# A change to a kernel

A Trainium2 kernel in Tile for eight cores. Each change is traced through the code before it is run; then its result is given, and at the end why.

## The inputs

From the reference program:

~~~python
D_MODEL = 1024
BATCH = 1
SEQ = 1024
DEPTH = 2
CHUNK = 64
ROPE_THETA = 10000.0
NORM_EPS = 1e-6
M_HEADS = 4
M_DQK = 64
M_DV = 128
CONV_K = 4
S_QHEADS = 8
S_KVHEADS = 2
S_HD = 64
S_WINDOW = 128
C_HEADS = 8
C_Q_LORA = 384
C_KV_LORA = 256
C_NOPE = 128
C_ROPE = 64
C_DV = 128
Q_BLOCK = 128
M_QK_W = M_HEADS * M_DQK
M_V_W = M_HEADS * M_DV
S_Q_W = S_QHEADS * S_HD
S_KV_W = S_KVHEADS * S_HD
MIX_EVEN = M_V_W + S_Q_W
MIX_ODD = C_HEADS * C_DV
EVEN_WIDTHS = (M_QK_W, M_QK_W, M_V_W, M_V_W, 2 * M_HEADS, S_Q_W, S_KV_W, S_KV_W, MIX_EVEN)
E_IN = sum(EVEN_WIDTHS)
ODD_WIDTHS = (C_Q_LORA, C_KV_LORA, C_ROPE, MIX_ODD)
O_IN = sum(ODD_WIDTHS)
N_EVEN = (DEPTH + 1) // 2
N_ODD = DEPTH // 2
kernel_name = "hybrid_mlstm_swa_mla_stream"
_drawn_inputs = setup_float32
def setup_float32(seed: int = 0) -> dict:
    key = jax.random.key(0)
    ks = jax.random.split(key, 20)
    nrm = jax.random.normal
    D = D_MODEL
    f_bias = 3.0 + 0.5 * nrm(ks[6], (N_EVEN, M_HEADS))
    i_bias = 0.1 * nrm(ks[7], (N_EVEN, M_HEADS))
    return {
        'x': nrm(ks[0], (BATCH, SEQ, D)),
        'c': nrm(ks[1], (BATCH, D)),
        'ada_w': nrm(ks[2], (DEPTH, D, 3 * D)) * D ** -0.5,
        'ada_b': 0.02 * nrm(ks[3], (DEPTH, 3 * D)),
        'norm_g': 1.0 + 0.1 * nrm(ks[4], (DEPTH, D)),
        'e_w_in': nrm(ks[5], (N_EVEN, D, E_IN)) * D ** -0.5,
        'e_conv_w': nrm(ks[8], (N_EVEN, CONV_K, 2 * M_QK_W)) * CONV_K ** -0.5,
        'e_gate_b': jnp.concatenate([i_bias, f_bias], axis=-1),
        'e_head_g': 1.0 + 0.1 * nrm(ks[9], (N_EVEN, M_V_W)),
        'e_sinks': 0.5 * nrm(ks[10], (N_EVEN, S_QHEADS)),
        'e_w_out': nrm(ks[11], (N_EVEN, MIX_EVEN, D)) * MIX_EVEN ** -0.5,
        'o_w_in': nrm(ks[12], (N_ODD, D, O_IN)) * D ** -0.5,
        'o_q_g': 1.0 + 0.1 * nrm(ks[13], (N_ODD, C_Q_LORA)),
        'o_kv_g': 1.0 + 0.1 * nrm(ks[14], (N_ODD, C_KV_LORA)),
        'o_w_uq': nrm(ks[15], (N_ODD, C_Q_LORA, C_HEADS * (C_NOPE + C_ROPE))) * C_Q_LORA ** -0.5,
        'o_w_ukv': nrm(ks[16], (N_ODD, C_KV_LORA, C_HEADS * (C_NOPE + C_DV))) * C_KV_LORA ** -0.5,
        'o_w_out': nrm(ks[17], (N_ODD, MIX_ODD, D)) * MIX_ODD ** -0.5,
        'final_g': 1.0 + 0.1 * nrm(ks[18], (D,)),
    }
def setup_float32(seed=0):
    import zlib
    import numpy as np
    out = dict(_drawn_inputs(seed))
    spreads = {}
    factors = {'ada_b': 2.777, 'e_head_g': 2.852, 'e_sinks': 8.0, 'o_q_g': 8.0}
    for name, (base, spread) in spreads.items():
        noise = np.random.default_rng([zlib.crc32(name.encode()), seed]).standard_normal(out[name].shape)
        drawn = base * np.exp(spread * noise) if base else spread * noise
        out[name] = __import__('jax').numpy.asarray(drawn.astype(out[name].dtype))
    for name, factor in factors.items():
        out[name] = (out[name] * factor).astype(out[name].dtype)
    return out
def setup_inputs():
    return {k: jnp.asarray(v).astype(jnp.bfloat16) for k, v in setup_float32(0).items()}
~~~

## The kernel

This version passes the check below. Parts that the changes do not touch are left out, as marked.

~~~python
import numpy as np
import ml_dtypes
import concourse.bass as bass
from concourse.libnrt import PhysicalAddress, get_dma_mask_from_physical, logical_to_physical_core_id
from concourse.kernels.custom_comms.operand import DstId, remote_transfer
from concourse import mybir
from concourse.kernels.custom_comms.mesh import tile_mesh_allgather_device, tile_mesh_alltoall_device
BF = mybir.dt.bfloat16
F32 = mybir.dt.float32
ALU = mybir.AluOpType
ACT = mybir.ActivationFunctionType
AX = mybir.AxisListType
GROUPS = [list(range(8))]
EPS = 1e-6
ALL = ("core_a", "core_b", "hbm")
def input_shard_spec():
    return {
        "x": (None, ALL, None),
        "ada_w": (None, None, ALL),
        "ada_b": (None, ALL),
        "e_sinks": (None, ALL),
        "o_w_uq": (None, None, ALL),
        "o_w_ukv": (None, None, ALL),
    }
def _const_table():
    ident = np.eye(128)
    rot = np.zeros((128, 128))
    for g in range(2):
        for i in range(32):
            rot[64 * g + 32 + i, 64 * g + i] = -1.0
            rot[64 * g + i, 64 * g + 32 + i] = 1.0
    s = np.arange(128)
    mls = np.where(s[:, None] > s[None, :], 1e30, 0.0)
    mls4 = np.tile(mls, (1, 4))
    tri = np.where(s[:, None] <= s[None, :], 1.0, 0.0)
    shift = np.zeros((128, 128))
    for i in range(64):
        shift[i, 64 + i] = 1.0
    t = np.concatenate([ident, tri, rot, mls4, shift], axis=1)
    return t.astype(ml_dtypes.bfloat16)
def _mask_table():
    c = np.arange(1024) // 64
    r = np.arange(64)[:, None]
    swa = np.where((r < 16) & ((r > c) | (r < c - 1)) | (r == 16), -1e30, 0.0)
    att = np.where((r < 16) & (r > c), -1e30, 0.0)
    keys = np.concatenate([r == 16 + np.zeros((1, 64)), r == c], axis=1).astype(float)
    return np.concatenate([swa, att, keys], axis=1).astype(ml_dtypes.bfloat16)
def _sel_table():
    t = np.zeros((128, 8, 128))
    for g in range(3):
        for j in range(8):
            t[32 * g + j, j, :] = 1.0
    return t.reshape(128, 1024).astype(ml_dtypes.bfloat16)
def _rope_table():
    inv = 1.0 / (10000.0 ** (np.arange(0, 64, 2, dtype=np.float32) / 64))
    ang = np.arange(1024, dtype=np.float32)[None, :] * inv[:, None]
    cos = np.tile(np.cos(ang), (4, 1))
    sin = np.tile(np.sin(ang), (4, 1))
    return np.concatenate([cos, sin], axis=1).astype(ml_dtypes.bfloat16)
def kernel(tc, ins, outs):
    nc = tc.nc
    out = outs[0]
    V, S, T, G = nc.vector, nc.scalar, nc.tensor, nc.gpsimd
    ctab = nc.inline_tensor(_const_table(), "ctab")
    mtab = nc.inline_tensor(_mask_table(), "mtab")
    stab = nc.inline_tensor(_sel_table(), "stab")
    rtab = nc.inline_tensor(_rope_table(), "rtab")
    with (
# ... lines 69 to 74 left out
    ):
        def big(name="a"):
            return psa.tile([128, 512], F32, name=name, tag="a")
        def tpt(name="tp"):
            return pst.tile([128, 8, 128], BF, name=name, tag="tp")
        def fill(name="f"):
            return psf.tile([128, 512], F32, name=name, tag="f")
        smb = pss.tile([128, 512], F32, name="smb")
        SMC = {"pm0": 0, "pm1": 4, "bqk": 8, "pgt": 16, "pb": 32, "pbl": 40, "pul": 48, "pmp": 56, "pbc": 64, "prc": 80, "pr1": 88, "m1": 128, "m2": 264}
        def small(shape, name, tag=None):
            c = SMC[tag or name]
            n = int(np.prod(shape[1:]))
            v = smb[0:shape[0], c:c + n]
            return v.rearrange("p (a b) -> p a b", b=shape[2]) if len(shape) == 3 else v
        def after(inst, first):
            tc.add_manual_dep(inst.ins, first.ins.name, mybir.DependencyInfo(mybir.DependencyClass.Sync, mybir.DependencyReason.DATA), reason="order")
        def heat(src, n, w=256):
            ps = fill("heat")
            for _ in range(n):
                T.matmul(ps[:, 0:w], onesb[:], src, start=True, stop=True)
        warm = sb.tile([128, 2], F32, name="warm")
        V.memset(warm[:], 0.0)
        S.activation(warm[:, 1:2], warm[:, 0:1], ACT.Tanh)
        xr = sb.tile([128, 1024], BF, name="xr")
        nc.sync.dma_start(out=xr[:], in_=ins["x"][0])
        rows = sb.tile([39, 128], BF, name="rows")
        S.dma_start(out=rows[0:8, :], in_=ins["c"][0].rearrange("(k p) -> k p", p=128))
        S.dma_start(out=rows[24:30, :], in_=ins["ada_b"][:, :].rearrange("l (k p) -> (l k) p", p=128))
        idt = sb.tile([128, 256], BF, name="idt")
        nc.sync.dma_start(out=idt[:], in_=ctab[:, 0:256])
        adat = sb.tile([128, 2, 8, 384], BF, name="adat", tag="ada")
# ... lines 106 to 108 left out
        S.dma_start(out=rows[8:24, :], in_=ins["norm_g"][:, :].rearrange("l (k p) -> (l k) p", p=128))
        pid = nc.sync.partition_id()
# ... lines 111 to 113 left out
        wrs = sb.tile([128, 2, 8, 386], BF, name="wrs", tag="wrs")
        wr = wrs[:, 0]
        ws = wrs[:, 1]
        GC, VM, VS, QK, SQ = slice(0, 2), slice(2, 66), slice(66, 130), slice(130, 258), slice(258, 386)
        def wload(c0, n, off):
            return nc.sync.dma_start(out=wr[:, :, c0:c0 + n], in_=ew[:, :, bass.ds(off, n)])
        wload(0, 1, hm + 1536)
# ... lines 121 to 123 left out
        bg = []
        def later(eng, **kw):
            bg.append(eng.dma_start(**kw))
        gb = sb.tile([128, 2], BF, name="gb")
        later(nc.sync, out=gb[:, 0:1], in_=ins["e_gate_b"][0:1, bass.ds(hm, 1)].partition_broadcast(128))
        later(nc.sync, out=gb[:, 1:2], in_=ins["e_gate_b"][0:1, bass.ds(hm + 4, 1)].partition_broadcast(128))
        later(nc.sync, out=rows[35:39, 0:64], in_=ins["e_conv_w"][0][:, bass.ds(hm * 64, 64)])
        later(nc.sync, out=rows[35:39, 64:128], in_=ins["e_conv_w"][0][:, bass.ds(hm * 64 + 256, 64)])
# ... lines 132 to 135 left out
        sel = sb.tile([128, 8, 128], BF, name="sel", tag="t_sel")
        later(nc.sync, out=sel[:].rearrange("p a f -> p (a f)"), in_=stab[:, :])
        later(nc.sync, out=rows[30:33, :], in_=ins["o_q_g"][0].rearrange("(k p) -> k p", p=128))
        later(nc.sync, out=rows[33:35, :], in_=ins["o_kv_g"][0].rearrange("(k p) -> k p", p=128))
        ct = sb.tile([128, 768], BF, name="ct")
        later(nc.sync, out=ct[:], in_=ctab[:, 256:1024])
        rt = sb.tile([128, 2, 1024], BF, name="rt")
        later(nc.sync, out=rt[:], in_=rtab[:, :].rearrange("p (a f) -> p a f", a=2))
        qs = sb.tile([128, 1024], BF, name="qs", tag="t_qs")
        ks = sb.tile([128, 1088], BF, name="ks", tag="t_ks")
        G.memset(ks[0:64, 0:64], 0.0)
        later(nc.sync, out=qs[64:128, :], in_=mtab[:, 0:1024])
        later(nc.sync, out=ks[64:128, :], in_=mtab[:, 2048:3136])
        sk = sb.tile([128, 1], BF, name="sk")
        later(nc.sync, out=sk[:], in_=ins["e_sinks"][0:1, 0:1].partition_broadcast(128))
        later(nc.sync, out=ada[1], in_=adr[1])
        wo = sb.tile([128, 8, 512], BF, name="wo", tag="wo")
        wz = sb.tile([128, 8, 1024], BF, name="wz", tag="wz")
        later(nc.sync, out=wo[:], in_=ew[:, :, 1024:1536])
        hg = sb.tile([128, 512], BF, name="hg")
        later(nc.sync, out=hg[:], in_=ins["e_head_g"][0:1, :].partition_broadcast(128))
        for h in range(2):
            later(nc.sync, out=wz[:, 4 * h:4 * h + 4, :], in_=ew[:, 4 * h:4 * h + 4, 2312:3336])
        wout0 = sb.tile([128, 8, 1024], BF, name="wout0", tag="wout0")
# ... lines 160 to 162 left out
        woi = sb.tile([128, 8, 704], BF, name="woi")
# ... lines 164 to 166 left out
        wuq = sb.tile([128, 3, 192], BF, name="wuq")
        later(nc.sync, out=wuq[:], in_=ins["o_w_uq"][0].rearrange("(k p) f -> p k f", p=128))
        wukv = sb.tile([128, 2, 256], BF, name="wukv")
        later(nc.sync, out=wukv[:], in_=ins["o_w_ukv"][0].rearrange("(k p) f -> p k f", p=128))
        fg = sb.tile([128, 1024], BF, name="fg")
        later(nc.sync, out=fg[:], in_=ins["final_g"][:].unsqueeze(0).partition_broadcast(128))
        ident = idt[:, 0:128]
        rot = ct[:, 0:128]
        mmls = ct[:, 128:640]
        shf = ct[:, 640:768]
        onesf = sb.tile([128, 128], F32, name="onesf")
        G.memset(onesf[:], 1.0)
        nhalf = sb.tile([128, 4], F32, name="nhalf")
        G.memset(nhalf[:], -0.5)
        onesb = sb.tile([128, 128], BF, name="onesb")
        G.memset(onesb[:], 1.0)
        Rs = sb.tile([128, 128], BF, name="Rs")
        G.memset(Rs[:], 0.0)
        def rpow(r, n=1):
            G.tensor_tensor(r, r, nhalf[:, 0:n], ALU.pow)
        acc0 = sb.tile([128, 2], F32, name="acc0")
        junk0 = wk.tile([128, 1024], BF, name="junk0", tag="junk")
        S.activation(junk0[:, 0:512], xr[:, 0:512], ACT.Square, scale=1024 ** -0.5, accum_out=acc0[:, 0:1])
        V.tensor_tensor_reduce(junk0[:, 512:1024], xr[:, 512:1024], xr[:, 512:1024], 1.0 / 1024, 0.0, ALU.mult, ALU.add, acc0[:, 1:2])
        r0 = sb.tile([128, 1], F32, name="r0")
        V.tensor_scalar(r0[:], acc0[:, 0:1], acc0[:, 1:2], EPS, ALU.add, ALU.add)
        rpow(r0[:])
        xn = sb.tile([128, 1024], BF, name="xn", tag="t_xn")
        V.tensor_scalar(xn[:, 0:512], xr[:, 0:512], r0[:, 0:1], None, ALU.mult)
        V.tensor_scalar(xn[:, 512:1024], xr[:, 512:1024], r0[:, 0:1], None, ALU.mult)
        xnT = sb.tile([128, 8, 128], BF, name="xnT", tag="t_xnT")
        tp = tpt()
# ... lines 199 to 201 left out
        tp = tpt()
# ... lines 203 to 205 left out
        smt = sb.tile([128, 40], F32, name="smt")
        tsm = pst.tile([128, 40], BF, name="tsm", tag="tp")
        T.transpose(tsm[:, 0:8], rows[0:8, :], ident[0:8, 0:8])
        V.tensor_copy(smt[:, 0:8], tsm[:, 0:8])
        th = sb.tile([128, 8], F32, name="th")
        S.activation(th[:], smt[:, 0:8], ACT.Tanh, scale=0.5)
        cs0 = sb.tile([128, 8], F32, name="cs0")
        V.scalar_tensor_tensor(cs0[:], th[:], 1.0, smt[:, 0:8], ALU.add, ALU.mult)
        csil = sb.tile([128, 8], BF, name="csil")
        V.tensor_scalar(csil[:], cs0[:], 0.5, None, ALU.mult)
        mods = [sb.tile([128, 8, 3], F32, name=f"mod{l}") for l in range(2)]
        mod_own = sb.tile([128, 6], F32, name="mod_own")
        def gemv(l):
            pm = fill(f"pm{l}")
            for j in range(3):
                for k in range(8):
                    T.matmul(pm[:, j:j + 1], ada[l][:, k, j * 128:(j + 1) * 128], csil[:, k:k + 1], start=(k == 0), stop=(k == 7))
            return V.tensor_tensor(mod_own[:, 3 * l:3 * l + 3], pm[:, 0:3], smt[:, 24 + 3 * l:27 + 3 * l], ALU.add)
        tsm1 = pst.tile([128, 40], BF, name="tsm1", tag="tp")
# ... lines 225 to 228 left out
        def mod_a(l):
            mm = mods[l][:].rearrange("p r j -> p (r j)")
            a = sb.tile([128, 8], F32, name=f"a{l}")
            V.scalar_tensor_tensor(a[:], mm[:, 8:16], 1.0, smt[:, 8 + 8 * l:16 + 8 * l], ALU.add, ALU.mult)
            shb = sb.tile([128, 8], BF, name=f"shb{l}")
            V.tensor_copy(shb[:], mm[:, 0:8])
            return a, mm[:, 0:8], mm[:, 16:24], shb
        recs = sb.tile([128, 2, 8, 4, 128], BF, name="recs", tag="recs")
        rec = [recs[:, h] for h in range(2)]
        with tc.collective(replica_groups=GROUPS, shared_outs=[recs[:], mods[0][:]], sems=3) as cc:
            def xsend(h):
                cc.remote_dma_broadcast_einops(rec[h].rearrange("p r k f -> p r (k f)"), xnT[:, 4 * h:4 * h + 4, :].rearrange("p k f -> p (k f)"), remote_sem=cc.sems[h], repeat="R p f -> S p R f")
            xsend(0)
# ... lines 242 to 252 left out
        def shb_row(k):
            return shb0[:, k:k + 1].to_broadcast([128, 128])
# ... lines 255 to 259 left out
        gbf = sb.tile([128, 2], F32, name="gbf")
        abias = V.tensor_tensor(gbf[:], pb1[:, 0:2], gb[:], ALU.add)
        bcols = sb.tile([128, 2], F32, name="bcols")
        V.tensor_copy(bcols[:, 0:1], pb1[:, 2:3])
        identf = sb.tile([128, 128], F32, name="identf")
        G.tensor_copy(identf[:], ident)
        trif = sb.tile([128, 128], F32, name="trif")
        G.tensor_copy(trif[:], idt[:, 128:256])
        def xblk(k, b):
            return rec[k // 4][:, b, k % 4, :]
        def xhalf(k, h):
            return rec[k // 4][:, 4 * h:4 * h + 4, k % 4, :]
# ... lines 272 to 275 left out
        li = sb.tile([128, 8], F32, name="li")
        fp = sb.tile([128, 8], F32, name="fp")
        V.tensor_scalar(fp[:], pgt[:, :, 1], gbf[:, 1:2], None, ALU.add)
        V.tensor_scalar(li[:], pgt[:, :, 0], gbf[:, 0:1], None, ALU.add)
        af = sb.tile([128, 8], F32, name="af")
# ... lines 281 to 283 left out
        lf = sb.tile([128, 8], F32, name="lf")
        V.scalar_tensor_tensor(lf[:], fp[:], 0.0, af[:], ALU.min, ALU.subtract)
        xq = sb.tile([128, 1028], BF, name="xq", tag="t_xq")
# ... lines 287 to 299 left out
        tsm2 = pst.tile([128, 40], BF, name="tsm2", tag="tp")
        tr2 = T.transpose(tsm2[:, 0:39], rows[0:39, :], ident[0:39, 0:39])
        V.tensor_copy(smt[:, 30:39], tsm2[:, 30:39])
        diag = sb.tile([128, 4, 128], BF, name="diag")
# ... lines 304 to 313 left out
        brow = sb.tile([128, 128], F32, name="brow")
# ... lines 315 to 319 left out
        u = sb.tile([128, 8], F32, name="u")
        V.tensor_tensor(u[:], li[:], pb[:], ALU.subtract)
        bcol = sb.tile([128, 8], F32, name="bcol")
        V.tensor_copy(bcol[:], pb[:])
        blr = sb.tile([1, 8], F32, name="blr")
# ... lines 325 to 327 left out
        U = sb.tile([8, 128], F32, name="U")
        uT = sb.tile([8, 128], F32, name="uT")
# ... lines 330 to 333 left out
        mrow = sb.tile([1, 9], F32, name="mrow")
# ... lines 335 to 338 left out
        row2 = sb.tile([1, 16], F32, name="row2")
# ... lines 340 to 343 left out
        R = sb.tile([8, 128], F32, name="R")
        mp = sb.tile([8, 1], F32, name="mp")
# ... lines 346 to 348 left out
        R1 = sb.tile([8, 128], F32, name="R1")
# ... lines 350 to 354 left out
        bc = sb.tile([128, 16], F32, name="bc")
        V.tensor_copy(bc[:], pbc[:])
        ex = sb.tile([128, 4, 8], F32, name="ex")
# ... lines 358 to 363 left out
        qkT = sb.tile([128, 1024], BF, name="qkT", tag="t_qT")
        qT = qkT[0:64, :]
        kT = sb.tile([64, 1024], BF, name="kT", tag="t_kT")
        for h in range(2):
# ... lines 368 to 371 left out
            tq = wk.tile([128, 512], BF, name="tq", tag="tq")
# ... lines 373 to 378 left out
        krow = sb.tile([128, 8, 64], BF, name="krow")
        S.copy(krow[:], tpk[:, :, 64:128])
        def rope(src_fn, outa, outb, name, bias):
            for h in range(2):
                ps = big(name + "x")
                src_fn(ps, h)
                xs = wk.tile([128, 512], BF, name=name + "xs", tag="rxs")
                if bias is None:
                    S.copy(xs[:], ps[:])
                else:
                    S.activation(xs[:], ps[:], ACT.Identity, bias=bias)
                t1 = wk.tile([128, 512], BF, name=name + "t1", tag="rt1")
                t2 = wk.tile([128, 512], BF, name=name + "t2", tag="rt2")
                V.tensor_tensor(t2[:], xs[:], rt[:, 1, h * 512:(h + 1) * 512], ALU.mult)
                V.tensor_tensor(t1[:], xs[:], rt[:, 0, h * 512:(h + 1) * 512], ALU.mult)
                pr = big(name + "r")
                T.matmul(pr[:], rot, t2[:], start=True, stop=False)
                T.matmul(pr[:], ident, t1[:], start=False, stop=True)
                S.copy(outa[:, h * 512:(h + 1) * 512], pr[0:64, :])
                V.tensor_copy(outb[:, h * 512:(h + 1) * 512], pr[64:128, :])
        def sproj(ps, h):
            for k in range(8):
                T.matmul(ps[:].rearrange("p (r f) -> p r f", r=4), ws[:, k, SQ], xhalf(k, h), start=(k == 0), stop=(k == 7))
        rope(sproj, qs[0:64, :], ks[0:64, 64:1088], "rs", bcols[:, 1:2])
        vm1 = sb.tile([128, 8, 65], BF, name="vm1")
        G.memset(vm1[:, :, 64:65], 1.0)
        vs = sb.tile([128, 8, 64], BF, name="vs")
# ... lines 406 to 413 left out
        snd = sb.tile([128, 8, 130], BF, name="snd")
        skf = sb.tile([128, 1], F32, name="skf")
        V.tensor_copy(skf[:], sk[:])
        mx = sb.tile([128, 8], F32, name="mx")
        nmx = sb.tile([128, 8], F32, name="nmx")
        rs = sb.tile([128, 8], F32, name="rs")
        est = sb.tile([128, 8], F32, name="est")
        Ps = sb.tile([128, 8, 256], BF, name="Ps", tag="t_Ps")
# ... lines 422 to 438 left out
        D = sb.tile([128, 8, 128], BF, name="D", tag="t_D")
        PT = sb.tile([128, 8, 128], BF, name="PT", tag="t_PT")
        vw = sb.tile([128, 8, 65], BF, name="vw", tag="t_vw")
# ... lines 442 to 454 left out
        PsT = sb.tile([128, 8, 256], BF, name="PsT", tag="t_PsT")
# ... lines 456 to 473 left out
        Cf = sb.tile([64, 8, 65], F32, name="Cf", tag="t_snd_")
# ... lines 475 to 477 left out
        Cb = sb.tile([64, 8, 65], BF, name="Cb")
        S.activation(Cb[:, 0:4, :], Cf[:, 0:4, :], ACT.Copy, scale=1.0 / 32)
        S.activation(Cb[:, 4:8, :], Cf[:, 4:8, :], ACT.Copy, scale=1.0 / 32)
        num = sb.tile([128, 8, 65], F32, name="num", tag="t_num")
        hq = sb.tile([128, 8, 64], F32, name="hq", tag="t_hq")
        ssv = sb.tile([128, 8], F32, name="ssv")
# ... lines 484 to 498 left out
        dd = sb.tile([128, 8], F32, name="dd")
# ... lines 500 to 510 left out
        woiz = sb.tile([128, 8, 1024], BF, name="woiz", tag="recs")
        wout1 = sb.tile([128, 8, 1024], BF, name="wout1", tag="ada")
        oo = ins["o_w_out"][0].rearrange("(k p) f -> p k f", p=128)
        hTo = sb.tile([128, 8, 128], BF, name="hTo", tag="t_hTo")
# ... lines 515 to 519 left out
        def zo(w, c0):
            ps = fill("pz")
            for k in range(8):
                T.matmul(ps[:], hTo[:, k, :], w[:, k, c0:c0 + 512], start=(k == 0), stop=(k == 7))
            t = wk.tile([128, 512], BF, name="tz", tag="tz")
            S.activation(t[:], ps[:], ACT.Tanh, scale=0.5)
            return ps, t
        Gm = sb.tile([128, 512], BF, name="Gm")
        Gs = sb.tile([128, 512], BF, name="Gs")
        _, t = zo(wo, 0)
        g1 = sb.tile([128, 512], BF, name="g1")
        V.scalar_tensor_tensor(g1[:], t[:], 1.0, hg[:], ALU.add, ALU.mult)
        ps, t = zo(wz, 0)
        g2 = sb.tile([128, 512], BF, name="g2")
        V.scalar_tensor_tensor(g2[:], t[:], 1.0, ps[:], ALU.add, ALU.mult)
        V.tensor_tensor(Gm[:], g1[:], g2[:], ALU.mult)
        ps, t = zo(wz, 512)
        V.scalar_tensor_tensor(Gs[:], t[:], 1.0, ps[:], ALU.add, ALU.mult)
        xT = sb.tile([128, 8, 128], BF, name="xT")
        xtp = psf.tile([128, 8, 128], BF, name="xtp", tag="f")
# ... lines 540 to 542 left out
        a1, sh1, g1c, shb1 = mod_a(1)
        woia = sb.tile([128, 8, 704], BF, name="woia", tag="wrs")
# ... lines 545 to 550 left out
        shw = sb.tile([128, 704], F32, name="shw")
        for c0, n in ((0, 384), (384, 320)):
# ... lines 553 to 558 left out
        rcv = sb.tile([128, 8, 130], BF, name="rcv")
        tile_mesh_alltoall_device(tc, rcv[:], snd[:], replica_groups=GROUPS)
        rst = sb.tile([128, 4], F32, name="rst")
# ... lines 562 to 564 left out
        y = sb.tile([128, 1024], BF, name="y", tag="t_y")
        y2 = wk.tile([128, 8, 64], BF, name="y2", tag="tq")
# ... lines 567 to 572 left out
        yT = sb.tile([128, 8, 128], BF, name="yT", tag="t_yT")
        for ks_, eng in ((range(4, 8), S.copy), (range(4), V.tensor_copy)):
# ... lines 575 to 578 left out
        x1T = sb.tile([128, 8, 128], F32, name="x1T", tag="t_PsT")
        x1b = sb.tile([128, 8, 128], BF, name="x1b", tag="t_hn")
        sqb = sb.tile([128, 8, 128], BF, name="sqb", tag="t_hq")
# ... lines 582 to 598 left out
        r1 = sb.tile([128, 1], F32, name="r1")
        V.tensor_scalar(r1[:], pr1[:, 0:1], 1.0 / 1024, EPS, ALU.mult, ALU.add)
        rpow(r1[:])
        lf32 = sb.tile([128, 704], F32, name="lf32", tag="t_Ps")
        acq = [sb.tile([128, 1], F32, name=f"acq{h}") for h in range(2)]
        lat = sb.tile([128, 768], BF, name="lat", tag="t_xq")
        G.memset(lat[:, 704:768], 0.0)
        latT = sb.tile([128, 6, 128], BF, name="latT", tag="t_num")
        junk = wk.tile([128, 1024], BF, name="junk", tag="junk")
        V.scalar_tensor_tensor(lf32[:, 384:704], pl2[:, 0:320], r1[:, 0:1], shw[:, 384:704], ALU.mult, ALU.add)
        S.activation(junk[:, 0:256], lf32[:, 384:640], ACT.Square, scale=256 ** -0.5, accum_out=acq[1][:])
        S.copy(lat[:, 640:704], lf32[:, 640:704])
# ... lines 611 to 616 left out
        for h in (1, 0):
            if h:
                V.tensor_scalar(lat[:, 384:640], lf32[:, 384:640], acq[1][:], None, ALU.mult)
            else:
                lat_end = V.tensor_scalar(lat[:, 0:384], lf32[:, 0:384], acq[0][:], None, ALU.mult)
            tp = tpt("tpl")
            for k in range(3):
                T.transpose(tp[:, k, :], lat[:, (3 * h + k) * 128:(3 * h + k + 1) * 128], ident)
            V.tensor_copy(latT[:, 3 * h:3 * h + 2, :], tp[:, 0:2, :])
            S.copy(latT[:, 3 * h + 2, :], tp[:, 2, :])
        cT = sb.tile([128, 2, 8, 3, 128], BF, name="cT", tag="wz")
        with tc.collective(replica_groups=GROUPS, shared_outs=[cT[:]], sems=2) as cc:
            for h in (1, 0):
                cc.remote_dma_broadcast_einops(cT[:, h].rearrange("p r k f -> p r (k f)"), latT[:, 3 * h:3 * h + 3, :].rearrange("p k f -> p (k f)"), remote_sem=cc.sems[h], repeat="R p f -> S p R f")
            for h in (1, 0):
                cc.wait_inc(cc.sems[h], 16, acquire=[cT[:, h]])
        def cq(k, s):
            return cT[:, 0, s, k, :]
        def ckv(k, s):
            return cT[:, 1, s, k, :]
        wuqg = sb.tile([128, 3, 256], BF, name="wuqg")
        G.memset(wuqg[:, :, 192:256], 0.0)
        for k in range(3):
            w = V.tensor_scalar(wuqg[:, k, 0:192], wuq[:, k, :], smt[:, 30 + k:31 + k], None, ALU.mult)
            after(w, lat_end)
        wukvg = sb.tile([128, 2, 256], BF, name="wukvg")
        for k in range(2):
            w = V.tensor_scalar(wukvg[:, k, :], wukv[:, k, :], smt[:, 33 + k:34 + k], None, ALU.mult)
            after(w, lat_end)
        kn = sb.tile([128, 1024], BF, name="kn", tag="t_xnT")
        qn = sb.tile([128, 1024], BF, name="qn", tag="t_xn")
        vv = sb.tile([128, 8, 128], BF, name="vv", tag="t_D")
        for h in range(2):
            ps = big("pkn")
            for k in range(2):
                T.matmul(ps[:].rearrange("p (r f) -> p r f", r=4), wukvg[:, k, 0:128], ckv(k, slice(4 * h, 4 * h + 4)), start=(k == 0), stop=(k == 1))
            kni = V.tensor_copy(kn[:, h * 512:(h + 1) * 512], ps[:])
        for h in range(2):
            ps = big("pvv")
            for b in range(4):
                for k in range(2):
                    T.matmul(ps[:, b * 128:(b + 1) * 128], ckv(k, 4 * h + b), wukvg[:, k, 128:256], start=(k == 0), stop=(k == 1))
            S.copy(vv[:, 4 * h:4 * h + 4, :].rearrange("p c f -> p (c f)"), ps[:])
        qr = sb.tile([128, 1024], BF, name="qr", tag="t_qT")
        kr = sb.tile([128, 1024], BF, name="kr", tag="t_kT")
        nc.sync.dma_start(out=qr[64:128, :], in_=mtab[:, 1024:2048])
        nc.sync.dma_start(out=kr[64:128, :], in_=mtab[:, 2112:3136])
        def lproj(ps, h):
            pv = ps[:].rearrange("p (r f) -> p r f", r=4)
            T.matmul(pv, shf, cT[:, 1, 4 * h:4 * h + 4, 2, :], start=True, stop=False)
            for k in range(3):
                T.matmul(pv, wuqg[:, k, 128:256], cq(k, slice(4 * h, 4 * h + 4)), start=False, stop=(k == 2))
        rope(lproj, qr[0:64, :], kr[0:64, :], "rl", None)
        for h in range(2):
            ps = big("pqn")
            for k in range(3):
                T.matmul(ps[:].rearrange("p (r f) -> p r f", r=4), wuqg[:, k, 0:128], cq(k, slice(4 * h, 4 * h + 4)), start=(k == 0), stop=(k == 2))
            S.copy(qn[:, h * 512:(h + 1) * 512], ps[:])
        dr1 = sb.tile([128, 128], F32, name="dr1")
# ... lines 676 to 678 left out
        r1b = sb.tile([128, 128], F32, name="r1b")
        S.copy(r1b[:], pr1b[:, 0:128])
        h1T = sb.tile([128, 8, 128], BF, name="h1T", tag="t_y")
        hw = sb.tile([128, 8, 128], BF, name="hw", tag="t_snd_")
# ... lines 683 to 688 left out
        x1 = sb.tile([128, 1024], F32, name="x1", tag="wo")
        for h in range(2):
            ps = fill("px1")
            for j in range(4):
                T.transpose(ps[:, j * 128:(j + 1) * 128], x1T[:, 4 * h + j, :], identf[:])
            S.copy(x1[:, h * 512:(h + 1) * 512], ps[:])
        gb1 = sb.tile([128, 1024], BF, name="gb1")
        for h in range(2):
            ps = fill("pg")
            for k in range(4):
                dg = wk.tile([128, 128], BF, name="dg", tag="dg")
                w = V.tensor_scalar(dg[:], ident, g1c[:, 4 * h + k:4 * h + k + 1], None, ALU.mult)
                after(w, lat_end)
                T.matmul(ps[:, k * 128:(k + 1) * 128], onesb[:], dg[:], start=True, stop=True)
            S.copy(gb1[:, h * 512:(h + 1) * 512], ps[:])
# ... lines 704 to 706 left out
        fa = sb.tile([128, 4, 8, 256], BF, name="fa", tag="recs")
        for q in range(4):
            G.memset(fa[:, q], 0.0)
        SC = 192.0 ** -0.5
        snd2 = sb.tile([128, 8, 128], BF, name="snd2", tag="t_PT")
        Pns = {}
        def scores(i):
            nk = (i + 1) * 128
            qb = slice(i * 128, (i + 1) * 128)
            banks = []
            for c0 in range(0, nk, 512):
                w = min(512, nk - c0)
                ps = big("pAS")
                T.matmul(ps[:, 0:w], qn[:, qb], kn[:, c0:c0 + w], start=True, stop=False)
                T.matmul(ps[:, 0:w], qr[:, qb], kr[:, c0:c0 + w], start=False, stop=True)
                banks.append((ps, c0, w))
            mxa = wk.tile([128, 2], F32, name="mxa", tag="mxa")
            for n, (ps, c0, w) in enumerate(banks):
                V.tensor_reduce(mxa[:, n:n + 1], ps[:, 0:w], AX.X, ALU.max)
            nm = wk.tile([128, 1], F32, name="nm", tag="nm")
            if len(banks) == 2:
                V.tensor_scalar(nm[:], mxa[:, 0:1], mxa[:, 1:2], -SC, ALU.max, ALU.mult)
            else:
                V.tensor_scalar(nm[:], mxa[:, 0:1], -SC, None, ALU.mult)
            P = wk.tile([128, 1024], BF, name="P", tag="junk")
            sums = wk.tile([128, 2], F32, name="sums", tag="sums")
            for n, (ps, c0, w) in enumerate(banks):
                S.activation(P[:, c0:c0 + w], ps[:, 0:w], ACT.Exp, scale=SC, bias=nm[:, 0:1], accum_out=sums[:, n:n + 1])
            rv = wk.tile([128, 1], F32, name="rv", tag="rv")
            if len(banks) == 2:
                V.tensor_scalar(rv[:], sums[:, 0:1], sums[:, 1:2], 2.0, ALU.add, ALU.mult)
            else:
                V.tensor_scalar(rv[:], sums[:, 0:1], 2.0, None, ALU.mult)
            V.reciprocal(rv[:], rv[:])
            Pn = wk.tile([128, 1024], BF, name="Pn", tag="Pn")
            pni = V.tensor_scalar(Pn[:, 0:nk], P[:, 0:nk], rv[:, 0:1], None, ALU.mult)
            Pns[i] = (Pn, pni)
        def values(i):
            Pn = Pns[i][0]
            tp = tpt("tpP")
            for j in range(i + 1):
                T.transpose(tp[:, j, :], Pn[:, j * 128:(j + 1) * 128], ident)
            PT2 = wk.tile([128, 8, 128], BF, name="PT2", tag="PT2")
            hh = (2 * (i + 1) + 2) // 3
            V.tensor_copy(PT2[:, 0:hh, :], tp[:, 0:hh, :])
            if i + 1 > hh:
                S.copy(PT2[:, hh:i + 1, :], tp[:, hh:i + 1, :])
            po = small([128, 128], "po", "m1") if i % 2 else fill("po")[:, 0:128]
            for j in range(i + 1):
                T.matmul(po, vv[:, j, :], PT2[:, j, :], start=(j == 0), stop=(j == i))
            S.copy(snd2[:, i, :], po)
        zg = sb.tile([128, 8, 128], BF, name="zg", tag="t_hTo")
        def zgate(h, first):
            ps = fill("pz1")
            for c in range(4):
                for k in range(8):
                    w = T.matmul(ps[:, c * 128:(c + 1) * 128], woiz[:, k, (4 * h + c) * 128:(4 * h + c + 1) * 128], h1T[:, k, :], start=(k == 0), stop=(k == 7))
                    if c == 0 and k == 0:
                        after(w, first)
            t = wk.tile([128, 512], BF, name="tz1", tag="tz")
            S.activation(t[:], ps[:], ACT.Tanh, scale=0.5)
            V.scalar_tensor_tensor(zg[:, 4 * h:4 * h + 4, :].rearrange("p c f -> p (c f)"), t[:], 1.0, ps[:], ALU.add, ALU.mult)
        order = [3, 7, 6, 5, 4, 2, 1, 0]
        for n, i in enumerate(order):
# ... lines 771 to 773 left out
            if n in (2, 4):
                zgate(n // 2 - 1, Pns[order[n - 1]][1])
        values(order[-1])
        heat(snd2[:, 1:3, :].rearrange("p k f -> p (k f)"), 20)
        rcv2 = sb.tile([128, 8, 128], BF, name="rcv2", tag="t_qs")
        tile_mesh_alltoall_device(tc, rcv2[:], snd2[:], replica_groups=GROUPS)
        y1T = sb.tile([128, 8, 128], BF, name="y1T", tag="t_ks")
        for h in range(2):
            V.tensor_tensor(y1T[:, 4 * h:4 * h + 4, :], rcv2[:, 4 * h:4 * h + 4, :], zg[:, 4 * h:4 * h + 4, :], ALU.mult)
        x2 = sb.tile([128, 1024], F32, name="x2", tag="t_sel")
        acc2 = sb.tile([128, 2], F32, name="acc2")
        for h in range(2):
# ... lines 786 to 788 left out
            t = wk.tile([128, 512], F32, name="tw", tag="Pn")
            V.tensor_tensor(t[:], ps[:], gb1[:, h * 512:(h + 1) * 512], ALU.mult)
            V.tensor_tensor(x2[:, h * 512:(h + 1) * 512], t[:], x1[:, h * 512:(h + 1) * 512], ALU.add)
            junk = wk.tile([128, 1024], BF, name="junk2", tag="junk")
            S.activation(junk[:, 0:512], x2[:, h * 512:(h + 1) * 512], ACT.Square, scale=1024 ** -0.5, accum_out=acc2[:, h:h + 1])
        r2 = sb.tile([128, 1], F32, name="r2")
        V.tensor_scalar(r2[:], acc2[:, 0:1], acc2[:, 1:2], EPS, ALU.add, ALU.add)
        rpow(r2[:])
        fin = sb.tile([128, 1024], BF, name="fin", tag="t_yT")
        V.scalar_tensor_tensor(fin[:, 0:512], x2[:, 0:512], r2[:, 0:1], fg[:, 0:512], ALU.mult, ALU.mult)
        V.scalar_tensor_tensor(fin[:, 512:1024], x2[:, 512:1024], r2[:, 0:1], fg[:, 512:1024], ALU.mult, ALU.mult)
        with tc.collective(replica_groups=GROUPS, shared_outs=[fa[:]], sems=4) as cc:
            for arm in tc.SwitchCoreId([mybir.EngineType.Pool]):
# ... lines 802 to 807 left out
                if rank == 0:
                    for q in range(4):
                        cc.wait_inc(cc.sems[q], 96, acquire=[fa[:, q]])
        for q in range(4):
            [nc.sync, S][q % 2].dma_start(out=out[0].rearrange("(r p) f -> p r f", p=128)[:, :, q * 256:(q + 1) * 256], in_=fa[:, q])
~~~

## The check

Each version is built for the chip and then run in the instruction-level simulator with its race detector on. The run must end, and the outputs must be finite and agree with the reference within bounds. A version can fail by a data race, a semaphore race, a deadlock, NaN or inf, wrong values, a read of memory that it has not written, or a refusal by the build. The simulator fills memory that was never written with NaN and refuses most reads of bytes that still belong to an earlier tile. Tile gives a tile its slot at its first write; tiles of one tag take their slots in the order in which the code first writes them, while other ready work may be reordered; a deadlock over slots is found when the kernel is built. The race detector takes semaphore waits and drains, with what follows from them, as order. Queue order serves between TensorE's matmuls and transposes, except in the row-tile case below; on another engine it does not order a compute instruction's write after an earlier compute instruction's read, whatever the distance. It also counts as data races, when nothing orders them, two engines on one PSUM bank and 32-partition quadrant, reads included; two matmuls from different row tiles of one tiling mode into one bank and quadrant; and two Pool instructions in which different Q7 cores both read or both write the same 16 partitions, the cores being counted from each operand's start partition. A wait on an engine's compute instruction covers its earlier compute instructions. Most reads of SBUF or PSUM bytes last written under another tensor's name are refused, padding included.

## Change 1, to the kernel above

~~~diff
--- before.py
+++ after.py
@@ -19,7 +19,6 @@
         "ada_w": (None, None, ALL),
         "ada_b": (None, ALL),
         "e_sinks": (None, ALL),
-        "o_w_uq": (None, None, ALL),
         "o_w_ukv": (None, None, ALL),
     }
 def _const_table():
@@ -51,12 +50,18 @@
         for j in range(8):
             t[32 * g + j, j, :] = 1.0
     return t.reshape(128, 1024).astype(ml_dtypes.bfloat16)
+def _rope_angles():
+    inv = 1.0 / (10000.0 ** (np.arange(0, 64, 2, dtype=np.float32) / 64))
+    return np.arange(1024, dtype=np.float32)[None, :] * inv[:, None]
 def _rope_table():
-    inv = 1.0 / (10000.0 ** (np.arange(0, 64, 2, dtype=np.float32) / 64))
-    ang = np.arange(1024, dtype=np.float32)[None, :] * inv[:, None]
+    ang = _rope_angles()
     cos = np.tile(np.cos(ang), (4, 1))
     sin = np.tile(np.sin(ang), (4, 1))
     return np.concatenate([cos, sin], axis=1).astype(ml_dtypes.bfloat16)
+def _row_table():
+    t = _rope_angles().T
+    c, n = np.cos(t), np.sin(t)
+    return np.concatenate([c, c, -n, n], axis=1).astype(np.float32)
 def kernel(tc, ins, outs):
     nc = tc.nc
     out = outs[0]
@@ -65,6 +70,7 @@
     mtab = nc.inline_tensor(_mask_table(), "mtab")
     stab = nc.inline_tensor(_sel_table(), "stab")
     rtab = nc.inline_tensor(_rope_table(), "rtab")
+    rowt = nc.inline_tensor(_row_table(), "rowt")
     with (
         tc.sbuf_pool(name="sb", bufs=1) as sb,
         tc.sbuf_pool(name="wk", bufs=2) as wk,
@@ -164,8 +170,13 @@
         oi = ins["o_w_in"][0].rearrange("(k p) f -> p k f", p=128)
         for h in range(2):
             later(nc.sync, out=woi[:, 4 * h:4 * h + 4, :], in_=oi[:, 4 * h:4 * h + 4, 0:704])
-        wuq = sb.tile([128, 3, 192], BF, name="wuq")
-        later(nc.sync, out=wuq[:], in_=ins["o_w_uq"][0].rearrange("(k p) f -> p k f", p=128))
+        rto = sb.tile([128, 2, 128], BF, name="rto")
+        later(nc.sync, out=rto[:], in_=rtab[:, :].rearrange("p (a f) -> p a f", a=2)[:, :, bass.ds(pid * 128, 128)])
+        rro = sb.tile([128, 128], F32, name="rro")
+        later(nc.sync, out=rro[:], in_=rowt[bass.ds(pid * 128, 128), :])
+        mo = sb.tile([128, 2, 128], BF, name="mo")
+        later(nc.sync, out=mo[64:128, 0, :], in_=mtab[:, bass.ds(pid * 128 + 1024, 128)])
+        later(nc.sync, out=mo[64:128, 1, :], in_=mtab[:, bass.ds(pid * 128 + 2112, 128)])
         wukv = sb.tile([128, 2, 256], BF, name="wukv")
         later(nc.sync, out=wukv[:], in_=ins["o_w_ukv"][0].rearrange("(k p) f -> p k f", p=128))
         fg = sb.tile([128, 1024], BF, name="fg")
@@ -535,6 +546,11 @@
         V.tensor_tensor(Gm[:], g1[:], g2[:], ALU.mult)
         ps, t = zo(wz, 512)
         V.scalar_tensor_tensor(Gs[:], t[:], 1.0, ps[:], ALU.add, ALU.mult)
+        wuq = sb.tile([128, 3, 1536], BF, name="wuq", tag="wo")
+        for k in range(3):
+            uqs = ins["o_w_uq"][0][k * 128:(k + 1) * 128, :].rearrange("p (h d) -> p h d", d=192)
+            nc.sync.dma_start(out=wuq[:, k, 0:1024].rearrange("p (h d) -> p h d", d=128), in_=uqs[:, :, 0:128])
+            nc.sync.dma_start(out=wuq[:, k, 1024:1536].rearrange("p (h d) -> p h d", d=64), in_=uqs[:, :, 128:192])
         xT = sb.tile([128, 8, 128], BF, name="xT")
         xtp = psf.tile([128, 8, 128], BF, name="xtp", tag="f")
         for k in range(8):
@@ -599,79 +615,90 @@
         r1 = sb.tile([128, 1], F32, name="r1")
         V.tensor_scalar(r1[:], pr1[:, 0:1], 1.0 / 1024, EPS, ALU.mult, ALU.add)
         rpow(r1[:])
-        lf32 = sb.tile([128, 704], F32, name="lf32", tag="t_Ps")
+        lf32 = sb.tile([128, 704], F32, name="lf32", tag="t_sel")
         acq = [sb.tile([128, 1], F32, name=f"acq{h}") for h in range(2)]
-        lat = sb.tile([128, 768], BF, name="lat", tag="t_xq")
-        G.memset(lat[:, 704:768], 0.0)
-        latT = sb.tile([128, 6, 128], BF, name="latT", tag="t_num")
+        lat = sb.tile([128, 704], BF, name="lat", tag="t_xq")
+        latTk = sb.tile([128, 3, 128], BF, name="latTk", tag="t_num")
+        latTq = sb.tile([128, 3, 128], BF, name="latTq")
+        sndq = sb.tile([128, 8, 256], BF, name="sndq", tag="t_Ps")
+        G.tensor_copy(latTk[64:128, 2, :], mo[64:128, 1, :])
+        G.tensor_copy(sndq[64:128, :, 128:256], mo[64:128, 0, :].unsqueeze(1).to_broadcast([64, 8, 128]))
+        krt = sb.tile([128, 2, 64], F32, name="krt")
         junk = wk.tile([128, 1024], BF, name="junk", tag="junk")
         V.scalar_tensor_tensor(lf32[:, 384:704], pl2[:, 0:320], r1[:, 0:1], shw[:, 384:704], ALU.mult, ALU.add)
         S.activation(junk[:, 0:256], lf32[:, 384:640], ACT.Square, scale=256 ** -0.5, accum_out=acq[1][:])
-        S.copy(lat[:, 640:704], lf32[:, 640:704])
+        V.tensor_tensor(krt[:, 0, :], lf32[:, 640:704], rro[:, 0:64], ALU.mult)
+        V.tensor_tensor(krt[:, 1, 0:32], lf32[:, 672:704], rro[:, 64:96], ALU.mult)
+        V.tensor_tensor(krt[:, 1, 32:64], lf32[:, 640:672], rro[:, 96:128], ALU.mult)
+        V.tensor_tensor(lat[:, 640:704], krt[:, 0, :], krt[:, 1, :], ALU.add)
         V.scalar_tensor_tensor(lf32[:, 0:384], pl1[:, 0:384], r1[:, 0:1], shw[:, 0:384], ALU.mult, ALU.add)
         V.tensor_scalar(acq[1][:], acq[1][:], EPS, None, ALU.add)
         rpow(acq[1][:])
         S.activation(junk[:, 256:640], lf32[:, 0:384], ACT.Square, scale=384 ** -0.5, accum_out=acq[0][:])
         V.tensor_scalar(acq[0][:], acq[0][:], EPS, None, ALU.add)
         rpow(acq[0][:])
-        for h in (1, 0):
-            if h:
-                V.tensor_scalar(lat[:, 384:640], lf32[:, 384:640], acq[1][:], None, ALU.mult)
+        V.tensor_scalar(lat[:, 384:640], lf32[:, 384:640], acq[1][:], None, ALU.mult)
+        tp = tpt("tpl")
+        for k in range(2):
+            T.transpose(tp[:, k, :], lat[:, 384 + k * 128:512 + k * 128], ident)
+        T.transpose(tp[0:64, 2, :], lat[:, 640:704], ident)
+        for k in range(2):
+            V.tensor_scalar(latTk[:, k, :], tp[:, k, :], smt[:, 33 + k:34 + k], None, ALU.mult)
+        S.copy(latTk[0:64, 2, :], tp[0:64, 2, :])
+        lat_end = V.tensor_scalar(lat[:, 0:384], lf32[:, 0:384], acq[0][:], None, ALU.mult)
+        tp = tpt("tpl")
+        for k in range(3):
+            T.transpose(tp[:, k, :], lat[:, k * 128:(k + 1) * 128], ident)
+        for k in range(3):
+            if k == 1:
+                S.activation(latTq[:, k, :], tp[:, k, :], ACT.Copy, scale=smt[:, 30 + k:31 + k])
             else:
-                lat_end = V.tensor_scalar(lat[:, 0:384], lf32[:, 0:384], acq[0][:], None, ALU.mult)
-            tp = tpt("tpl")
+                V.tensor_scalar(latTq[:, k, :], tp[:, k, :], smt[:, 30 + k:31 + k], None, ALU.mult)
+        psr = big("pqr")
+        for c in range(4):
             for k in range(3):
-                T.transpose(tp[:, k, :], lat[:, (3 * h + k) * 128:(3 * h + k + 1) * 128], ident)
-            V.tensor_copy(latT[:, 3 * h:3 * h + 2, :], tp[:, 0:2, :])
-            S.copy(latT[:, 3 * h + 2, :], tp[:, 2, :])
-        cT = sb.tile([128, 2, 8, 3, 128], BF, name="cT", tag="wz")
-        with tc.collective(replica_groups=GROUPS, shared_outs=[cT[:]], sems=2) as cc:
-            for h in (1, 0):
-                cc.remote_dma_broadcast_einops(cT[:, h].rearrange("p r k f -> p r (k f)"), latT[:, 3 * h:3 * h + 3, :].rearrange("p k f -> p (k f)"), remote_sem=cc.sems[h], repeat="R p f -> S p R f")
-            for h in (1, 0):
-                cc.wait_inc(cc.sems[h], 16, acquire=[cT[:, h]])
-        def cq(k, s):
-            return cT[:, 0, s, k, :]
-        def ckv(k, s):
-            return cT[:, 1, s, k, :]
-        wuqg = sb.tile([128, 3, 256], BF, name="wuqg")
-        G.memset(wuqg[:, :, 192:256], 0.0)
-        for k in range(3):
-            w = V.tensor_scalar(wuqg[:, k, 0:192], wuq[:, k, :], smt[:, 30 + k:31 + k], None, ALU.mult)
-            after(w, lat_end)
-        wukvg = sb.tile([128, 2, 256], BF, name="wukvg")
-        for k in range(2):
-            w = V.tensor_scalar(wukvg[:, k, :], wukv[:, k, :], smt[:, 33 + k:34 + k], None, ALU.mult)
-            after(w, lat_end)
+                T.matmul(psr[:, c * 128:(c + 1) * 128], wuq[:, k, 1024 + c * 128:1152 + c * 128], latTq[:, k, :], start=(k == 0), stop=(k == 2))
+        xs = wk.tile([128, 512], BF, name="qxs", tag="rxs")
+        S.copy(xs[:], psr[:])
+        qt1 = wk.tile([128, 512], BF, name="qt1", tag="rt1")
+        qt2 = wk.tile([128, 512], BF, name="qt2", tag="rt2")
+        for t_, a in ((qt2, 1), (qt1, 0)):
+            V.tensor_tensor(t_[:].rearrange("p (c f) -> p c f", c=4), xs[:].rearrange("p (c f) -> p c f", c=4), rto[:, a, :].unsqueeze(1).to_broadcast([128, 4, 128]), ALU.mult)
+        for h in range(2):
+            ps = big("pqn")
+            for j in range(4):
+                for k in range(3):
+                    T.matmul(ps[:, j * 128:(j + 1) * 128], wuq[:, k, (4 * h + j) * 128:(4 * h + j + 1) * 128], latTq[:, k, :], start=(k == 0), stop=(k == 2))
+            eng = V.tensor_copy if h else S.copy
+            eng(sndq[:, 4 * h:4 * h + 4, 0:128], ps[:].rearrange("p (j f) -> p j f", j=4))
+        pr = big("pqrr")
+        T.matmul(pr[:], rot, qt2[:], start=True, stop=False)
+        T.matmul(pr[:], ident, qt1[:], start=False, stop=True)
+        sq_ = sndq[:].rearrange("p (c t) f -> p c t f", t=2)
+        S.copy(sq_[0:64, :, 0, 128:256], pr[0:64, :].rearrange("p (c f) -> p c f", c=4))
+        V.tensor_copy(sq_[0:64, :, 1, 128:256], pr[64:128, :].rearrange("p (c f) -> p c f", c=4))
+        cTk = sb.tile([128, 8, 3, 128], BF, name="cTk", tag="wz")
+        rcvq = sb.tile([128, 8, 256], BF, name="rcvq", tag="wout0")
+        with tc.collective(replica_groups=GROUPS, shared_outs=[cTk[:], rcvq[:]], sems=2) as cc:
+            cc.remote_dma_broadcast_einops(cTk[:].rearrange("p r k f -> p r (k f)"), latTk[:].rearrange("p k f -> p (k f)"), remote_sem=cc.sems[0], repeat="R p f -> S p R f")
+            cc.remote_dma_broadcast_einops(rcvq[:], sndq[:], remote_sem=cc.sems[1], rearrange="R P S F -> S P R F")
+            cc.wait_inc(cc.sems[0], 16, acquire=[cTk[:]])
+            cc.wait_inc(cc.sems[1], 16, acquire=[rcvq[:]])
         kn = sb.tile([128, 1024], BF, name="kn", tag="t_xnT")
-        qn = sb.tile([128, 1024], BF, name="qn", tag="t_xn")
         vv = sb.tile([128, 8, 128], BF, name="vv", tag="t_D")
-        for h in range(2):
-            ps = big("pkn")
-            for k in range(2):
-                T.matmul(ps[:].rearrange("p (r f) -> p r f", r=4), wukvg[:, k, 0:128], ckv(k, slice(4 * h, 4 * h + 4)), start=(k == 0), stop=(k == 1))
-            kni = V.tensor_copy(kn[:, h * 512:(h + 1) * 512], ps[:])
-        for h in range(2):
-            ps = big("pvv")
-            for b in range(4):
+        def kvproj():
+            for h in range(2):
+                ps = big("pkn")
                 for k in range(2):
-                    T.matmul(ps[:, b * 128:(b + 1) * 128], ckv(k, 4 * h + b), wukvg[:, k, 128:256], start=(k == 0), stop=(k == 1))
-            S.copy(vv[:, 4 * h:4 * h + 4, :].rearrange("p c f -> p (c f)"), ps[:])
-        qr = sb.tile([128, 1024], BF, name="qr", tag="t_qT")
-        kr = sb.tile([128, 1024], BF, name="kr", tag="t_kT")
-        nc.sync.dma_start(out=qr[64:128, :], in_=mtab[:, 1024:2048])
-        nc.sync.dma_start(out=kr[64:128, :], in_=mtab[:, 2112:3136])
-        def lproj(ps, h):
-            pv = ps[:].rearrange("p (r f) -> p r f", r=4)
-            T.matmul(pv, shf, cT[:, 1, 4 * h:4 * h + 4, 2, :], start=True, stop=False)
-            for k in range(3):
-                T.matmul(pv, wuqg[:, k, 128:256], cq(k, slice(4 * h, 4 * h + 4)), start=False, stop=(k == 2))
-        rope(lproj, qr[0:64, :], kr[0:64, :], "rl", None)
-        for h in range(2):
-            ps = big("pqn")
-            for k in range(3):
-                T.matmul(ps[:].rearrange("p (r f) -> p r f", r=4), wuqg[:, k, 0:128], cq(k, slice(4 * h, 4 * h + 4)), start=(k == 0), stop=(k == 2))
-            S.copy(qn[:, h * 512:(h + 1) * 512], ps[:])
+                    T.matmul(ps[:].rearrange("p (r f) -> p r f", r=4), wukv[:, k, 0:128], cTk[:, 4 * h:4 * h + 4, k, :], start=(k == 0), stop=(k == 1))
+                kni = V.tensor_copy(kn[:, h * 512:(h + 1) * 512], ps[:])
+            for h in range(2):
+                ps = big("pvv")
+                for b in range(4):
+                    for k in range(2):
+                        T.matmul(ps[:, b * 128:(b + 1) * 128], cTk[:, 4 * h + b, k, :], wukv[:, k, 128:256], start=(k == 0), stop=(k == 1))
+                S.copy(vv[:, 4 * h:4 * h + 4, :].rearrange("p c f -> p (c f)"), ps[:])
+            return kni
         dr1 = sb.tile([128, 128], F32, name="dr1")
         V.tensor_scalar(dr1[:], ident, r1[:, 0:1], None, ALU.mult)
         pr1b = fill("pr1b")
@@ -686,21 +713,18 @@
                 V.tensor_scalar(h1T[:, k, :], hw[:, k, :], a1[:, k:k + 1], sh1[:, k:k + 1], ALU.mult, ALU.add)
             else:
                 S.activation(h1T[:, k, :], hw[:, k, :], ACT.Identity, scale=a1[:, k:k + 1], bias=sh1[:, k:k + 1])
-        x1 = sb.tile([128, 1024], F32, name="x1", tag="wo")
-        for h in range(2):
-            ps = fill("px1")
-            for j in range(4):
-                T.transpose(ps[:, j * 128:(j + 1) * 128], x1T[:, 4 * h + j, :], identf[:])
-            S.copy(x1[:, h * 512:(h + 1) * 512], ps[:])
-        gb1 = sb.tile([128, 1024], BF, name="gb1")
-        for h in range(2):
-            ps = fill("pg")
-            for k in range(4):
-                dg = wk.tile([128, 128], BF, name="dg", tag="dg")
-                w = V.tensor_scalar(dg[:], ident, g1c[:, 4 * h + k:4 * h + k + 1], None, ALU.mult)
-                after(w, lat_end)
-                T.matmul(ps[:, k * 128:(k + 1) * 128], onesb[:], dg[:], start=True, stop=True)
-            S.copy(gb1[:, h * 512:(h + 1) * 512], ps[:])
+        zg = sb.tile([128, 8, 128], BF, name="zg", tag="t_hTo")
+        def zgate(h):
+            ps = fill("pz1")
+            for c in range(4):
+                for k in range(8):
+                    T.matmul(ps[:, c * 128:(c + 1) * 128], woiz[:, k, (4 * h + c) * 128:(4 * h + c + 1) * 128], h1T[:, k, :], start=(k == 0), stop=(k == 7))
+            t = wk.tile([128, 512], BF, name="tz1", tag="tz")
+            S.activation(t[:], ps[:], ACT.Tanh, scale=0.5)
+            V.scalar_tensor_tensor(zg[:, 4 * h:4 * h + 4, :].rearrange("p c f -> p (c f)"), t[:], 1.0, ps[:], ALU.add, ALU.mult)
+        zgate(0)
+        zgate(1)
+        kni = kvproj()
         for h in range(2):
             d = nc.sync.dma_start(out=wout1[:, 4 * h:4 * h + 4, :], in_=oo[:, 4 * h:4 * h + 4, :])
             after(d, kni)
@@ -712,13 +736,12 @@
         Pns = {}
         def scores(i):
             nk = (i + 1) * 128
-            qb = slice(i * 128, (i + 1) * 128)
             banks = []
             for c0 in range(0, nk, 512):
                 w = min(512, nk - c0)
                 ps = big("pAS")
-                T.matmul(ps[:, 0:w], qn[:, qb], kn[:, c0:c0 + w], start=True, stop=False)
-                T.matmul(ps[:, 0:w], qr[:, qb], kr[:, c0:c0 + w], start=False, stop=True)
+                T.matmul(ps[:, 0:w], rcvq[:, i, 0:128], kn[:, c0:c0 + w], start=True, stop=False)
+                T.matmul(ps[:, 0:w].rearrange("p (r f) -> p r f", f=128), rcvq[:, i, 128:256], cTk[:, c0 // 128:(c0 + w) // 128, 2, :], start=False, stop=True)
                 banks.append((ps, c0, w))
             mxa = wk.tile([128, 2], F32, name="mxa", tag="mxa")
             for n, (ps, c0, w) in enumerate(banks):
@@ -755,24 +778,30 @@
             for j in range(i + 1):
                 T.matmul(po, vv[:, j, :], PT2[:, j, :], start=(j == 0), stop=(j == i))
             S.copy(snd2[:, i, :], po)
-        zg = sb.tile([128, 8, 128], BF, name="zg", tag="t_hTo")
-        def zgate(h, first):
-            ps = fill("pz1")
-            for c in range(4):
-                for k in range(8):
-                    w = T.matmul(ps[:, c * 128:(c + 1) * 128], woiz[:, k, (4 * h + c) * 128:(4 * h + c + 1) * 128], h1T[:, k, :], start=(k == 0), stop=(k == 7))
-                    if c == 0 and k == 0:
-                        after(w, first)
-            t = wk.tile([128, 512], BF, name="tz1", tag="tz")
-            S.activation(t[:], ps[:], ACT.Tanh, scale=0.5)
-            V.scalar_tensor_tensor(zg[:, 4 * h:4 * h + 4, :].rearrange("p c f -> p (c f)"), t[:], 1.0, ps[:], ALU.add, ALU.mult)
+        x1 = sb.tile([128, 1024], F32, name="x1", tag="wo")
+        gb1 = sb.tile([128, 1024], BF, name="gb1")
+        def x1rows(h, first):
+            ps = fill("px1")
+            for j in range(4):
+                w = T.transpose(ps[:, j * 128:(j + 1) * 128], x1T[:, 4 * h + j, :], identf[:])
+                if j == 0:
+                    after(w, first)
+            S.copy(x1[:, h * 512:(h + 1) * 512], ps[:])
+        def gaterow(h, first):
+            ps = fill("pg")
+            for k in range(4):
+                dg = wk.tile([128, 128], BF, name="dg", tag="dg")
+                w = G.tensor_scalar(dg[:], ident, g1c[:, 4 * h + k:4 * h + k + 1], None, ALU.mult)
+                after(w, first)
+                T.matmul(ps[:, k * 128:(k + 1) * 128], onesb[:], dg[:], start=True, stop=True)
+            S.copy(gb1[:, h * 512:(h + 1) * 512], ps[:])
         order = [3, 7, 6, 5, 4, 2, 1, 0]
         for n, i in enumerate(order):
             scores(i)
             if n:
                 values(order[n - 1])
-            if n in (2, 4):
-                zgate(n // 2 - 1, Pns[order[n - 1]][1])
+            if 1 < n < 6:
+                (x1rows if n % 2 else gaterow)(n // 2 - 1, Pns[order[n - 1]][1])
         values(order[-1])
         heat(snd2[:, 1:3, :].rearrange("p k f -> p (k f)"), 20)
         rcv2 = sb.tile([128, 8, 128], BF, name="rcv2", tag="t_qs")
~~~

### Trace

1. Diff in order.
- `input_shard_spec` drops `o_w_uq`, so each core sees all 1536 columns.
- `_row_table`/`rowt` is new: [1024,128] fp32 holding c, c, -n, n.
- `rto`, `rro` and `mo` are new SBUF tiles loaded at offsets from `pid`.
- `wuq` becomes [128,3,1536] on tag "wo", loaded by six DMAs.
- `lf32` moves to t_sel, `sndq` takes t_Ps, `latTk` takes t_num, and `latTq` and `krt` are new.
- Two Pool copies write partitions 64 to 127 of `latTk` and `sndq`.
- Query projection and rope now run on the token owner. The collective broadcasts `cTk` (tag wz) and exchanges `rcvq` (tag wout0).
- `zgate` moves ahead of `kvproj`. `scores` reads `rcvq` and `cTk`. `x1rows`/`gaterow` run in the loop, with `dg` on Pool.

2. Key rope. The row table gives rro[:,0:64]=cos, 64:96=-sin, 96:128=sin. `krt[:, 1, 0:32]` is lf[672:704]·(-sin) and `krt[:, 1, 32:64]` is lf[640:672]·sin. `rot` holds -1 at (32+i, i) and +1 at (i, 32+i), which is the same rotation. `lat` columns 0:384, 384:640 and 640:704 are all written, so its 704 columns are covered.

3. Query weights. Head h has columns 192h to 192h+191. Nope parts go to 128h, rope parts to 1024+64h. For c=0 the stationary slice 1024:1152 holds heads 0 and 1; c=3 uses 1408:1536, heads 6 and 7. `sq_` with t=2 maps rows 0:64 to head 2c and rows 64:128 to head 2c+1. `rto` is tiled four times over 32 frequencies, so both halves match.

4. Mask rows. `mtab` has att at 1024:2048 and chunk keys at 2112:3136. Rank 7 reads 1920:2048 and 3008:3136, both inside the table's width of 3136. Each `rcvq[:, i, 128:256]` brings att for block i, and `cTk[:, b, 2, :]` brings keys for block b. The product equals the former qr/kr product.

5. Are any sent bytes unwritten? `latTk`: k=0,1 by VectorE; k=2 rows 0:64 by `S.copy(latTk[0:64, 2, :]`, rows 64:128 by Pool. `sndq`: columns 0:128 by `eng`; 128:256 rows 0:64 by the two `sq_` copies, rows 64:128 by Pool. `mo` is read only on 64:128, where the two DMAs write.

6. Gains. `smt` 30:33 is q_g and 33:35 is kv_g; both are now applied to the transposed latents instead of the weights. Contracting over the same index gives the same product. The raw `wukv` is therefore right.

7. Collective counts. The broadcast keeps the count 16 from eight senders. For `rcvq`, "R P S F -> S P R F" sends head slice S of each sender to core S, slot R; each core again receives from eight senders. The printed lines do not show the increments per slab, but eight arrivals match the 16 of the broadcast. Nothing printed contradicts it.

8. Slots. Tag "wo": `wo` (8192 B), `wuq` (9216 B), `x1` (4096 B), each first written after the last printed use of the one before. `x1` is first written at n=3, after all `wuq` matmuls. `lf32` sits between `sel` and `x2`; the remaining reads of `sel` are in left-out lines. New tiles add 512 (rto), 512 (rro), 512 (mo), 512 (krt) and 768 (latTq), plus 1024 for "wo". Removed are 1152, 1536 and 1024. The growth is about 128 B.

9. PSUM. In `latTq`, S and V read one bank; Tile serializes two engines in one tensor's bank. The transpose to `tp[0:64, 2, :]` is 64 columns of K=128, read only on rows 0:64. `psr`, `pqn`, `pqrr` each fill one 2 KiB bank and are drained by S or V in turn.

10. Scores. For i=4, nk=640: the second bank has c0=512, w=128, slice 4:5. For i=7 the slices are 0:4 and 4:8. Loop helpers: n=2 gaterow(0), n=3 x1rows(0), n=4 gaterow(1), n=5 x1rows(1). Every half of `gb1` and `x1` is written before the output stage.

11. Pool neighbours. `G.tensor_scalar(dg[:], ident, ...)` uses SBUF only, start partition 0. The new copies differ: `G.tensor_copy(latTk[64:128, 2, :], mo[64:128, 1, :])` and `G.tensor_copy(sndq[64:128, :, 128:256], ...)` start at 64. Counted from the operand's start, cores 0 to 3 serve partitions 64 to 127. The printed neighbours `rpow(r1[:])` and `rpow(acq[1][:])` span 128 partitions from 0, so cores 4 to 7 read and write those same partitions. Every other printed Pool operation starts at 0.

12. Does a wait separate them? The copies need `mo`'s DMAs and the release of `num` and `Ps`; none of these follows from `rpow(r1)`. `rpow(acq[1])` waits on VectorE's EPS add, which depends on `lf32` and the Square, not on the copies. If the copies are hoisted, `rpow(r1)` waits on the `pr1` sum, which does not read them either. The Trainium skill's GPSIMD page says consecutive Pool instructions are no barrier between cores. The bytes are different, so Tile's access history has no dependence to turn into a wait. The check's rule speaks of the same 16 partitions, not the same bytes.

13. `zgate` before `kvproj` uses `h1T` and `woiz`, both available by then. The `fa` memsets on tag recs wait for those matmuls, which precede them, so no cycle appears. `kni` is returned from the last `kn` copy for the `wout1` DMAs.

14. Weighing. Arithmetic, layout, coverage and slots hold. The one open fault is step 11: Pool operations starting at 64 beside ones starting at 0, unordered on either placement. The forecast is a data race between Pool instructions; the remaining doubt is whether Tile adds an unseen Pool wait, or whether the detector demands common bytes.

Verdict before the run: it fails with a data race (chance of passing: 36 in 100).

### Result

The version passed the check.

## Why change 1 passed

A near version was refused by the build:

~~~text
AssertionError: matmul: the stationary operand (lhsT) lowers to [[4608, 128], [192, 2], [1, 64]], which must be a [K, M] pattern with exactly one free dimension (got 3 dims including the partition dim); slice or rearrange lhsT so its free dims merge (the compiler back end: "RHS AP can only have one free dimension")
~~~

From that version to this one:

~~~diff
--- before.py
+++ after.py
@@ -548,5 +548,8 @@
         V.scalar_tensor_tensor(Gs[:], t[:], 1.0, ps[:], ALU.add, ALU.mult)
         wuq = sb.tile([128, 3, 1536], BF, name="wuq", tag="wo")
-        nc.sync.dma_start(out=wuq[:], in_=ins["o_w_uq"][0].rearrange("(k p) f -> p k f", p=128))
+        for k in range(3):
+            uqs = ins["o_w_uq"][0][k * 128:(k + 1) * 128, :].rearrange("p (h d) -> p h d", d=192)
+            nc.sync.dma_start(out=wuq[:, k, 0:1024].rearrange("p (h d) -> p h d", d=128), in_=uqs[:, :, 0:128])
+            nc.sync.dma_start(out=wuq[:, k, 1024:1536].rearrange("p (h d) -> p h d", d=64), in_=uqs[:, :, 128:192])
         xT = sb.tile([128, 8, 128], BF, name="xT")
         xtp = psf.tile([128, 8, 128], BF, name="xtp", tag="f")
@@ -653,8 +656,7 @@
                 V.tensor_scalar(latTq[:, k, :], tp[:, k, :], smt[:, 30 + k:31 + k], None, ALU.mult)
         psr = big("pqr")
-        wr_ = wuq[:].rearrange("p k (h d) -> p k h d", d=192)
         for c in range(4):
             for k in range(3):
-                T.matmul(psr[:, c * 128:(c + 1) * 128], wr_[:, k, 2 * c:2 * c + 2, 128:192], latTq[:, k, :], start=(k == 0), stop=(k == 2))
+                T.matmul(psr[:, c * 128:(c + 1) * 128], wuq[:, k, 1024 + c * 128:1152 + c * 128], latTq[:, k, :], start=(k == 0), stop=(k == 2))
         xs = wk.tile([128, 512], BF, name="qxs", tag="rxs")
         S.copy(xs[:], psr[:])
@@ -667,5 +669,5 @@
             for j in range(4):
                 for k in range(3):
-                    T.matmul(ps[:, j * 128:(j + 1) * 128], wr_[:, k, 4 * h + j, 0:128], latTq[:, k, :], start=(k == 0), stop=(k == 2))
+                    T.matmul(ps[:, j * 128:(j + 1) * 128], wuq[:, k, (4 * h + j) * 128:(4 * h + j + 1) * 128], latTq[:, k, :], start=(k == 0), stop=(k == 2))
             eng = V.tensor_copy if h else S.copy
             eng(sndq[:, 4 * h:4 * h + 4, 0:128], ps[:].rearrange("p (j f) -> p j f", j=4))
~~~

The easiest place to break was the rope half of the query weights. A head is 192 columns, so the 64 rope columns of two neighbouring heads lie 192 apart in the source layout. The near version passed `wr_[:, k, 2 * c:2 * c + 2, 128:192]` as the stationary operand. It lowers to `[[4608, 128], [192, 2], [1, 64]]`: 4608 = 3 × 1536 is the partition row, and two free dimensions remain. The message gives the rule: lhsT may have exactly one.

This version moves the regrouping into the loads. The DMA into `wuq[:, k, 1024:1536]` packs the eight 64-column rope parts side by side, and `wuq[:, k, 1024 + c * 128:1152 + c * 128]` is one run of 128. For c=3 it is 1408:1536, heads 6 and 7. The nope slices are contiguous as well, so every product keeps its meaning.

The collective closes too. Both transfers are pushes; eight senders adding 2 give the 16 that `cc.wait_inc` names.

The Pool copies starting at partition 64 brought no report. They write `latTk` and `sndq`, while `rpow` touches `r1` and `acq`: no common bytes, but the check counts shared partitions. By that rule waits probably ordered each such pair in the built schedule; the printed lines do not show which waits.

On a chip. No chip run of this version is shown, and a pass in the simulator leaves that open.

The trace in hindsight. Steps 12 and 14 went wrong. Step 11 counted the cores rightly for `G.tensor_copy(latTk[64:128, 2, :], ...)`, and step 12 read the check's rule rightly as one on partitions, not bytes. But step 12 looked only at direct dependences and left out that a wait on an engine's compute instruction covers its earlier compute instructions: `rpow(acq[1][:])` depends, through VectorE, on `rpow(r1[:])`, so copies queued before `rpow(r1[:])` are ordered before it. That does not order the copies against `rpow(r1[:])` itself, so the printed code leaves that pair open. Step 14's "unordered on either placement" is therefore false for `rpow(acq[1][:])` when the copies are hoisted before `rpow(r1[:])`, and unproved for the rest.

Step 3 checked the head order of `1024:1152` but never asked whether the stationary operand has one free dimension, the point the near version failed on. Step 7 left the increments open; 8 × 2 = 16 settles them. The 128 B growth in step 8 recounts correctly.

To carry over. When a matmul's stationary operand is cut from interleaved head columns, check that it lowers to one free dimension, and that any repacking load keeps the head order. Before forecasting a Pool race from core numbering, follow the waits that cover earlier Pool instructions, those through other engines included.
